# A change to a kernel

A Trainium2 kernel in Tile. Each change is traced through the code before it is run; then its result is given, and at the end why.

## The inputs

From the reference program:

~~~python
D_MODEL = 1024
BATCH = 1
SEQ = 1024
DEPTH = 1
PLE_DIM = 256
ATT_HEADS = 8
ATT_KV_HEADS = 2
HEAD_DIM = 64
ATT_WIDTH = ATT_HEADS * HEAD_DIM
KV_WIDTH = ATT_KV_HEADS * HEAD_DIM
WINDOW = 128
BLOCK_Q = 128
ROPE_THETA = 10000.0
RWKV_HEADS = 8
RWKV_HEAD = 64
RWKV_WIDTH = RWKV_HEADS * RWKV_HEAD
DECAY_LORA = 64
AAA_LORA = 64
GATE_LORA = 128
RWKV_GN_EPS = 64e-5
ATT_COLS = ATT_WIDTH + 2 * KV_WIDTH
SHIFT_COLS = 3 * RWKV_WIDTH + DECAY_LORA + AAA_LORA + GATE_LORA
GATE_COLS = 2 * D_MODEL
IN_WIDTH = ATT_COLS + SHIFT_COLS + GATE_COLS
N_GROUPS = 4
EXPERTS_PER_GROUP = 8
N_EXPERTS = N_GROUPS * EXPERTS_PER_GROUP
TOP_K = 2
D_EXPERT = 512
MOE_BLOCK = 256
NORM_EPS = 1e-6
NEG_INF = -1e30
kernel_name = "hybrid_swa_rwkv7_hiermoe_block"
~~~

The reference program's inputs, by name, type and shape:

~~~text
x: float32 [1, 1024, 1024]
p: float32 [1, 1, 1024, 256]
positions: int32 [1, 1024]
ln_mix: float32 [1, 1024]
w_in: float32 [1, 1024, 4608]
mu_shift: float32 [1, 1792]
w0: float32 [1, 512]
w_decay_up: float32 [1, 64, 512]
a0: float32 [1, 512]
w_aaa_up: float32 [1, 64, 512]
w_gate_up: float32 [1, 128, 512]
k_k: float32 [1, 512]
k_a: float32 [1, 512]
r_k: float32 [1, 512]
ln_x_w: float32 [1, 512]
ln_x_b: float32 [1, 512]
sinks: float32 [1, 8]
w_branch_att: float32 [1, 512, 1024]
w_branch_rwkv: float32 [1, 512, 1024]
w_out: float32 [1, 1024, 1024]
ln_moe: float32 [1, 1024]
w_group: float32 [1, 1024, 4]
b_group: float32 [1, 4]
w_expert: float32 [1, 1024, 32]
b_expert: float32 [1, 32]
w_gate_e: float32 [1, 32, 1024, 512]
w_up_e: float32 [1, 32, 1024, 512]
w_down_e: float32 [1, 32, 512, 1024]
ln_ple: float32 [1, 1024]
w_ple_gate: float32 [1, 1024, 1024]
w_ple_proj: float32 [1, 256, 1024]
ln_final: float32 [1024]
~~~

## The kernel

This version passes the check below. Parts that the changes do not touch are left out, as marked.

~~~python
import math
from contextlib import ExitStack
from itertools import chain
import concourse.bass as bass
import concourse.tile as tile
from concourse import mybir
from concourse._compat import with_exitstack
F32 = mybir.dt.float32
F32R = mybir.dt.float32r
I32 = mybir.dt.int32
U32 = mybir.dt.uint32
AF = mybir.ActivationFunctionType
ALU = mybir.AluOpType
AX = mybir.AxisListType
PSUM = bass.MemoryType.PSUM
DRAM = bass.MemoryType.DRAM
S = 1024
D = 1024
# ... lines 19 to 25 stand in the diff
VEC = {}
_o = 0
for _n, _c in (("ln_mix", 8), ("mu", 14), ("a0", 4), ("k_k", 4), ("k_a", 4), ("r_k", 4),
               ("ln_x_w", 4), ("ln_x_b", 4), ("ln_ple", 8), ("ln_moe", 8)):
    VEC[_n] = slice(_o, _o + _c)
    _o += _c
# ... lines 32 to 34 left out
for _n, _c in (("ident", 128), ("msk", 128), ("offm", 64), ("offt", 64), ("dm", 64), ("ind2", 2), ("i16", 256), ("tri", 128),
               ("bones", 128), ("band", 256), ("invf", 32)):
    CA[_n] = slice(_o, _o + _c)
    _o += _c
NCA = _o
CB = {}
_o = 0
for _n, _c in (("ident", 128), ("stri", 128), ("ones", 128), ("iota", 128), ("tok", 8),
               ("desc4", 4), ("desc8", 8), ("ecap", 10), ("jrow", NOV)):
    CB[_n] = slice(_o, _o + _c)
    _o += _c
NCB = _o
def _splits(c, bits, n):
    out = []
    for _ in range(n):
# ... lines 50 to 52 left out
        out.append(p)
        c -= p
    return out
class Kern:
    def __init__(self, tc, a):
        self.tc, self.nc, self.a = tc, tc.nc, a
    def mm(self, out, l, r, start=True, stop=True, skip=False):
        return self.nc.tensor.matmul(out, l, r, start=start, stop=stop, skip_group_check=skip)
# ... lines 61 to 63 left out
    def ptile(self, tag="w", bufs=None):
        return self.ps.tile([128, 512], F32, name="ps_" + tag, tag="py" if tag == "mm2" else tag, bufs=bufs or self.psb[tag])
    def blk(self, z, name, dt=F32):
        pool, n = self.big[z]
        return pool.tile([128, 4096], dt, name=name, tag="b" + z, bufs=n)
    def split_into(self, hi, lo, raw):
        self.nc.scalar.activation(hi, raw, AF.Copy)
        self.nc.vector.tensor_sub(lo, raw, hi.bitcast(F32))
    def split(self, raw, n, tag, bufs=2, shape=None):
        nc = self.nc
        shp = list(raw.shape)
        wh = self.wp.tile(shp, F32R, name=tag + "h", tag=tag + "h", bufs=bufs)
        wl = self.wp.tile(shp, F32R, name=tag + "l", tag=tag + "l", bufs=bufs)
        nc.scalar.activation(wh, raw, AF.Copy)
        nc.vector.tensor_sub(wl, raw, wh.bitcast(F32))
        return wh, wl
    def stage_a_load(self, xp):
        self.xs = []
        for t in range(8):
            x = xp.tile([128, D], F32, name="x", bufs=8)
            self.nc.sync.dma_start(x, self.a["x"][t * 128:(t + 1) * 128, :])
            self.xs.append(x)
    def stage_a(self, xp, hh, hl, hf):
# ... lines 87 to 91 left out
        sl = slice(hf * 512, hf * 512 + 512)
        for k in range(8):
# ... lines 94 to 97 left out
            nc.scalar.activation(hh[k][:, sl], p, AF.Copy, scale=g)
            nc.vector.scalar_tensor_tensor(hl[k][:, sl], p, g, hh[k][:, sl].bitcast(F32),
                                           op0=ALU.mult, op1=ALU.subtract)
    def gemm_steps(self, p, wh, wl, hh, hl, hf, nk):
        sl = slice(hf * 512, hf * 512 + 512)
        for k in range(nk):
            self.mm(p, wh[:, k, :], hh[k][:, sl], start=(k == 0), stop=False)
            self.mm(p, wh[:, k, :], hl[k][:, sl], start=False, stop=False)
            self.mm(p, wl[:, k, :], hh[k][:, sl], start=False, stop=(k == nk - 1))
            yield
    def chunk_gemm(self, wh, wl, hh, hl, hf, nk=8, tag="mm"):
        p = self.ptile(tag)
        for _ in self.gemm_steps(p, wh, wl, hh, hl, hf, nk):
            pass
        return p
    def w_cols(self, w, c0, n=128, nk=8):
        raw = self.wp.tile([128, 8, 128], F32, name="raw", tag="raw", bufs=2)
        v = raw[:, :nk, :n]
        self.nc.sync.dma_start(v, w.rearrange("(k p) n -> p k n", p=128)[:, :, c0:c0 + n])
        return v
    def w_chunks(self, w, c0, c1, nk=8):
        for c in range(c0 // 128, c1 // 128):
            wh, wl = self.split(self.w_cols(w, c * 128, nk=nk), 128, "w")
            yield c, wh, wl
    def stage_b_rwkv(self, hh, hl):
        nc = self.nc
        for c, wh, wl in self.w_chunks(self.a["w_in"], 768, 2560):
# ... lines 125 to 127 left out
            for hf in range(2):
                p = self.chunk_gemm(wh, wl, hh, hl, hf)
                t1 = self.ep.tile([128, 512], F32, name="t1", tag="ep", bufs=3)
                nc.scalar.activation(t1, p, AF.Copy, scale=om)
# ... lines 132 to 140 left out
    def qkv_out(self, c, hf, p):
        t1 = self.ep.tile([128, 512], F32, name="t1", tag="ep", bufs=3)
        self.nc.scalar.activation(t1, p, AF.Copy)
        self.nc.sync.dma_start(self.qkvd[c, :, hf * 512:hf * 512 + 512], t1)
    def stage_b_qkv(self, hh, hl, c0):
        for c, wh, wl in self.w_chunks(self.a["w_in"], c0 * 128, 768):
            for hf in range(2):
                self.qkv_out(c, hf, self.chunk_gemm(wh, wl, hh, hl, hf))
    def stage_b_gates(self, hh, hl):
# ... lines 150 to 152 left out
        for c in range(20, 36):
            wh, wl = nxt
            if c + 1 < 36:
                nxt = get(c + 1)
            for hf in range(2):
                p = self.ptile("mm")
                yield from self.gemm_steps(p, wh, wl, hh, hl, hf, 8)
                t1 = self.ep.tile([128, 512], F32, name="t1", tag="ep", bufs=3)
                nc.scalar.activation(t1, p, AF.Tanh, scale=0.5)
                nc.vector.tensor_scalar(t1, t1, 0.5, 0.5, op0=ALU.mult, op1=ALU.add)
                nc.sync.dma_start(self.gT[c - 20, :, hf * 512:hf * 512 + 512], t1)
    def fill(self, n):
        for _ in range(n):
            next(self.filler, None)
    def rope_tables(self, pool):
# ... lines 168 to 170 left out
        pi = pool.tile([128, 8], I32, name="pos_i")
# ... lines 172 to 178 left out
        nc.vector.tensor_tensor(r, pf[:, :, None].to_broadcast([128, 8, 32]),
                                invf[:, None, :].to_broadcast([128, 8, 32]), op=ALU.mult)
# ... lines 181 to 197 left out
    def att_block(self, n, ap):
        nc = self.nc
        cs = self.cos_sin
        tok = slice(n * 128, n * 128 + 128)
        cos = cs[:, n, 0, :]
        def rope(p, nh, dst_add):
# ... lines 204 to 206 left out
            nc.vector.tensor_tensor(ra, v, cos[:, None, None, :].to_broadcast([128, nh, 2, 32]), op=ALU.mult)
            for s in range(2):
                nc.vector.tensor_tensor(rb[:, :, s, :], v[:, :, 1 - s, :],
                                        cs[:, n, 1 + s, None, :].to_broadcast([128, nh, 32]), op=ALU.mult)
# ... lines 211 to 223 left out
        def kadd(ra, rb):
            f = lambda t: t.rearrange("p h s f -> p h (s f)")[:, :, None, :].to_broadcast([128, 2, 2, 64])
            nc.vector.tensor_add(kr, f(ra), f(rb))
        rope(pk[:, 0:128], 2, kadd)
        V = ap.tile([128, 128], F32, name="V", bufs=3)
        nc.scalar.activation(V, pk[:, 128:256], AF.Copy)
# ... lines 230 to 233 left out
        nc.scalar.activation(qT.rearrange("p a b -> p (a b)"), pt, AF.Copy)
# ... lines 235 to 245 left out
        for jj in range(2):
            for par in range(2):
                ps = self.ptile("c")
                rows = slice(par * 64, par * 64 + 64)
                pv = ps.rearrange("p (j k) -> p j k", j=2)[:, :, :nk]
                for j2 in range(2):
                    j = jj * 2 + j2
                    for hi, b in enumerate(halves):
                        self.mm(pv[:, j2, hi * 128:(hi + 1) * 128], qT[rows, j, :], self.kvs[n - 1 + b][0][rows, jj, :])
                dst = sm[:, jj * 2:jj * 2 + 2, par, :nk]
                nc.vector.scalar_tensor_tensor(dst, pv, 0.125, band[:, None, :].to_broadcast([128, 2, nk]),
                                               op0=ALU.mult, op1=ALU.add)
                nc.vector.tensor_reduce(mx.rearrange("p (a b) -> p a b", b=2)[:, jj * 2:jj * 2 + 2, par], dst,
                                        op=ALU.max, axis=AX.X)
# ... lines 260 to 271 left out
        py = self.ptile("py")
# ... lines 273 to 275 left out
        for j in range(4):
            pp = self.ptile("w")
            for par in range(2):
                for hi in range(len(halves)):
                    self.tr(pp[:, par * nk + hi * 128:par * nk + hi * 128 + 128],
                            sm[:, j, par, hi * 128:(hi + 1) * 128])
            PT = ap.tile([128, 512], F32, name="PT", bufs=2)
            if j % 2:
                nc.scalar.activation(PT[:, :2 * nk], pp[:, :2 * nk], AF.Copy)
            else:
                nc.vector.tensor_copy(PT[:, :2 * nk], pp[:, :2 * nk])
            g = j // 2
            for par in range(2):
                for hi, b in enumerate(halves):
                    self.mm(py[par * 64:par * 64 + 64, j * 128:(j + 1) * 128],
                            self.kvs[n - 1 + b][1][:, g * 64:(g + 1) * 64],
                            PT[:, par * nk + hi * 128:par * nk + hi * 128 + 128],
                            start=(hi == 0), stop=(hi == len(halves) - 1))
        yT = ap.tile([128, 4, 128], F32, name="yT", bufs=1)
        nc.scalar.activation(yT.rearrange("p a b -> p (a b)"), py, AF.Copy)
        nc.sync.dma_start(self.yaT.rearrange("c p t -> p c t")[:, :, tok], yT)
    def rwkv_front(self, b, rp):
        nc = self.nc
        st = {}
        tok = slice(b * 128, b * 128 + 128)
# ... lines 301 to 318 left out
        nc.scalar.activation(flat(sg), p, AF.Tanh, scale=0.5)
# ... lines 320 to 332 left out
        nc.scalar.activation(ei, pv, AF.Exp, scale=-1.0)
# ... lines 334 to 358 left out
        nc.scalar.activation(flat(na), flat(na), AF.Identity, scale=-0.5, bias=self.mhalf)
# ... lines 360 to 483 left out
    def rwkv_chunk(self, b, c, st, nxt, rp):
# ... lines 485 to 487 left out
            st["py"] = [self.ptile("py") for _ in range(2)]
# ... lines 489 to 511 left out
        last = b == 7 and c == 1
# ... lines 513 to 530 left out
    def rwkv_out(self, b, st, rp):
# ... lines 532 to 537 left out
        for par in range(2):
            nc.vector.tensor_reduce(s2[:, :, par], fy[par], op=ALU.add, axis=AX.X)
        nc.vector.tensor_scalar(st8, st8, -1.0 / 64, None, op0=ALU.mult)
        for par in range(2):
            nc.vector.tensor_tensor(yc[:, :, par, :], fy[par], s2[:, :, par, None].to_broadcast([128, 4, 64]), op=ALU.add)
# ... lines 543 to 546 left out
        nc.vector.tensor_reduce(vr, sq.rearrange("p a q v -> p (a q) v"), op=ALU.add, axis=AX.X)
        nc.vector.tensor_scalar(vr, vr, 1.0 / 64, 64e-5, op0=ALU.mult, op1=ALU.add)
        vr = self.rsqrt(rp, vr, "gn")
        nc.vector.tensor_tensor(ycf, ycf, vr[:, :, None].to_broadcast([128, 8, 64]), op=ALU.mult)
# ... lines 551 to 554 left out
        for j in range(4):
            nc.scalar.activation(yT[:, j, :], p[:, j * 128:(j + 1) * 128], AF.Identity,
                                 scale=self.vec[:, VEC["ln_x_w"]][:, j:j + 1],
# ... lines 558 to 565 left out
        st = sts[b]
# ... lines 567 to 579 left out
        st = sts[0] = self.rwkv_front(0, rp)
# ... lines 581 to 603 left out
    def mixer_consts_late(self):
        nc, a = self.nc, self.a
        nc.sync.dma_start(self.ca, a["ca"])
        nc.sync.dma_start(self.sinks, a["sinks"][None, :].to_broadcast([128, 8]))
# ... lines 608 to 618 left out
    def common(self, ctx):
        nc, tc = self.nc, self.tc
        gp = ctx.enter_context(tc.tile_pool(name="glob", bufs=1))
# ... lines 622 to 628 left out
        dp = ctx.enter_context(tc.tile_pool(name="dram", bufs=1, space=DRAM))
# ... lines 630 to 637 left out
        self.x2d = dp.tile([S, D], F32, name="x2d")
        self.h2d = dp.tile([S, D], F32, name="h2d")
        self.yb = dp.tile([2 * S, D], F32, name="yb")
        self.ovt = dp.tile([NOV * CAP, 4], F32, name="ovt")
        self.ps = ctx.enter_context(tc.tile_pool(name="ps", bufs=1, space=PSUM))
        self.psb = {"mm": 2, "w": 2, "c": 2, "py": 2, "mm2": 2}
    def mixer(self):
# ... lines 645 to 647 left out
        self.wp = self.c_w.enter_context(tc.tile_pool(name="wp", bufs=1, **R))
        self.ep = self.c_w.enter_context(tc.tile_pool(name="ep", bufs=1, **R))
        c_m = ExitStack()
        self.mixer_consts(c_m.enter_context(tc.tile_pool(name="mc", bufs=1, **R)))
        ks = lambda t: [t[k // 4][:, (k % 4) * S:(k % 4 + 1) * S] for k in range(8)]
        hh = ks([self.blk("0", f"hh{i}", F32R) for i in range(2)])
        hl = ks([self.blk("0", f"hl{i}", F32R) for i in range(2)])
        with tc.tile_pool(name="xp", bufs=1) as xp:
            self.stage_a_load(xp)
            w = [(c, *self.split(self.w_cols(self.a["w_in"], c * 128), 128, "w")) for c in range(2)]
            for hf in range(2):
                self.stage_a(xp, hh, hl, hf)
                for c, wh, wl in w:
                    self.qkv_out(c, hf, self.chunk_gemm(wh, wl, hh, hl, hf))
            self.mixer_consts_late()
        with tc.tile_pool(name="qk", bufs=1) as ap:
            self.stage_b_qkv(hh, hl, 2)
# ... lines 665 to 669 left out
            self.stage_b_rwkv(hh, hl)
        with tc.tile_pool(name="rp", bufs=1) as rp:
            sts = {}
            self.filler = chain(self.stage_b_gates(hh, hl), self.lazy(self.branch_a))
# ... lines 674 to 676 left out
            for _ in self.filler:
                pass
        c_m.close()
    @staticmethod
    def lazy(f):
        yield from f()
    def load_y(self, z, src, name):
        hi, lo = self.blk(z, name + "h", F32R), self.blk(z, name + "l", F32R)
        for c in range(4):
            for h in range(2):
                sl = slice(c * S + h * 512, c * S + h * 512 + 512)
                t = self.ep.tile([128, 512], F32, name="ysp", tag="ep", bufs=3)
                self.nc.sync.dma_start(t, src[c, :, h * 512:h * 512 + 512])
                self.split_into(hi[:, sl], lo[:, sl], t)
        return tuple([t[:, c * S:c * S + S] for c in range(4)] for t in (hi, lo))
    def branch(self, name, y, br, emit, tags):
        nc = self.nc
        n = 0
        for c2 in range(4):
            raw = self.wp.tile([128, 4, 256], F32, name="raw", tag="raw", bufs=2)
            nc.sync.dma_start(raw, self.a[name].rearrange("(k p) n -> p k n", p=128)[:, :, c2 * 256:c2 * 256 + 256])
            wh, wl = self.split(raw, 256, "w")
            for i in range(2):
                c = 2 * c2 + i
                cs = slice(i * 128, i * 128 + 128)
                for h in range(2):
# ... lines 703 to 706 left out
                    yield from self.gemm_steps(p, wh[:, :, cs], wl[:, :, cs], *y, h, 4)
                    emit(c, h, g, p)
    def branch_a(self):
# ... lines 710 to 713 left out
        yield from self.branch("w_branch_att", y, 0, emit, ("mm",))
    def branch_b(self):
        y = self.load_y("1", self.yrT, "yb")
        self.mhi = [self.blk("12"[h], f"mhi{h}", F32R) for h in range(2)]
        self.mlo = [self.blk("0", f"mlo{h}", F32R) for h in range(2)]
        nc = self.nc
        def emit(c, h, g, p):
            sl = slice(c * 512, c * 512 + 512)
# ... lines 722 to 726 left out
        for _ in self.branch("w_branch_rwkv", y, 1, emit, ("mm", "c")):
            pass
    def load_wo(self):
        his, los = [], []
        v = self.a["w_out"].rearrange("(k p) n -> p k n", p=128)
        for q, z in enumerate("02"):
            lo, hi = self.blk(z, f"wol{q}", F32R), self.blk(z, f"woh{q}", F32R)
            for k in range(4):
                sl = slice(k * D, k * D + D)
                raw = self.wp.tile([128, D], F32, name="raw", tag="raw", bufs=2)
                self.nc.sync.dma_start(raw, v[:, 4 * q + k, :])
                self.split_into(hi[:, sl], lo[:, sl], raw)
                los.append(lo[:, sl])
                his.append(hi[:, sl])
        return his, los
    def rms_rstd(self, pool, x, tag, junk=None):
        nc = self.nc
        jk = junk if junk is not None else pool.tile([128, D], F32, name="jk", tag="jk", bufs=1)
        m = pool.tile([128, 1], F32, name=tag + "m", tag=tag + "m", bufs=4)
        nc.scalar.activation(jk, x, AF.Square, accum_out=m)
        nc.vector.tensor_scalar(m, m, 1.0 / D, 1e-6, op0=ALU.mult, op1=ALU.add)
        return self.rsqrt(pool, m, tag)
    def rsqrt(self, pool, m, tag, bufs=2):
# ... lines 750 to 753 left out
        ri = r.bitcast(I32)
        nc.vector.tensor_scalar(ri, m.bitcast(I32), 1, None, op0=ALU.arith_shift_right)
        nc.vector.tensor_scalar(ri, ri, -1.0, 1597463007.0, op0=ALU.mult, op1=ALU.add)
        for _ in range(3):
# ... lines 758 to 761 left out
    def w_out(self, pool, w, rt):
        nc, a = self.nc, self.a
        wh, wl = w
        tags = ("mm", "c")
        prev = None
        for i in range(NT):
            tok = slice(i * 128, i * 128 + 128)
            x = pool.tile([128, D], F32, name="x2", bufs=3)
# ... lines 770 to 772 left out
            for n in range(2):
                sl = slice(n * 512, n * 512 + 512)
                p = self.ptile(tags[n])
                for k in range(8):
                    ms = slice(k * 512 + (i % 4) * 128, k * 512 + (i % 4) * 128 + 128)
                    self.mm(p, mh[:, ms], wh[k][:, sl], start=(k == 0), stop=False)
                    self.mm(p, mh[:, ms], wl[k][:, sl], start=False, stop=False)
                    self.mm(p, ml[:, ms], wh[k][:, sl], start=False, stop=(k == 7))
# ... lines 781 to 788 left out
                    prev = i, x, self.route_norm(pool, i, x, sq), self.ptile("py")
        for q in range(2):
            self.route_logits(pool, rt, *prev, q)
    def route_consts(self, pool, keep):
        nc, a = self.nc, self.a
        self.cb = pool.tile([128, NCB], F32, name="cb")
        nc.scalar.dma_start(self.cb, a["cb"])
        self.lnm = pool.tile([128, D], F32, name="lnm")
        nc.scalar.dma_start(self.lnm, a["ln_moe"][None, :].to_broadcast([128, D]))
# ... lines 798 to 800 left out
        nc.vector.tensor_tensor(self.wr, self.wr, self.vec[:, VEC["ln_moe"]][:, :, None].to_broadcast([128, 8, 36]),
                                op=ALU.mult)
        self.br = pool.tile([128, 36], F32, name="br")
        nc.scalar.dma_start(self.br[:, 0:4], a["b_group"][None, :].to_broadcast([128, 4]))
        nc.scalar.dma_start(self.br[:, 4:36], a["b_expert"][None, :].to_broadcast([128, 32]))
        self.M = keep.tile([128, NT, 2, 32], F32, name="M")
        self.pk = keep.tile([128, NT, 2], F32, name="pk")
        self.C = pool.tile([128, NT + 1, 32], F32, name="C")
        nc.vector.memset(self.C[:, 0], 0.0)
        self.val = keep.tile([128, NT, 2, 4], F32, name="val")
        nc.vector.memset(self.val, 0.0)
        tok = self.cb[:, CB["tok"]]
# ... lines 813 to 818 stand in the diff
        m = pool.tile([128, 1], F32, name="rmm", bufs=2)
        V.tensor_add(m, sq[:, 0:1], sq[:, 1:2])
        V.tensor_scalar(m, m, 1.0 / D, 1e-6, op0=ALU.mult, op1=ALU.add)
        r = self.rsqrt(pool, m, "rm")
        h = pool.tile([128, D], F32, name="h2", bufs=2)
        V.scalar_tensor_tensor(h, x, r, self.lnm, op0=ALU.mult, op1=ALU.mult)
        nc.sync.dma_start(self.h2d[i * 128:i * 128 + 128, :], h)
        return r
    def route_logits(self, pool, rt, i, x, r, pl, q):
# ... lines 828 to 832 left out
        nc.scalar.activation(hT.rearrange("p a b -> p (a b)"), p, AF.Copy)
# ... lines 834 to 837 left out
    def route_tile(self, rt, i, r, pl):
        nc, V, cb = self.nc, self.nc.vector, self.cb
        cnt = [0]
        def t(*shape):
            cnt[0] += 1
            return rt.tile([128] + list(shape), F32, name=f"ro{cnt[0]}", bufs=2)
        L = t(36)
        V.scalar_tensor_tensor(L, pl[:, 0:36], r, self.br, op0=ALU.mult, op1=ALU.add)
        def first_max(oh, src, n):
            mx, v, vm = t(1), t(n), t(1)
            V.tensor_reduce(mx, src, op=ALU.max, axis=AX.X)
            V.scalar_tensor_tensor(v, src, mx, cb[:, CB[f"desc{n}"]], op0=ALU.is_equal, op1=ALU.mult)
            V.tensor_reduce(vm, v, op=ALU.max, axis=AX.X)
# ... lines 851 to 856 left out
        V.tensor_scalar(dg, G, gm, None, op0=ALU.subtract)
        nc.scalar.activation(dg, dg, AF.Exp, accum_out=rc[:, 0:1])
        es4, es, es2 = t(4, 8), t(8), t(8)
        V.tensor_tensor(es4, EL, ohg[:, :, None].to_broadcast([128, 4, 8]), op=ALU.mult)
        V.tensor_reduce(es, es4.rearrange("p g e -> p e g"), op=ALU.add, axis=AX.X)
# ... lines 862 to 865 left out
        V.tensor_tensor(M.rearrange("p k (g e) -> p k g e", g=4), oh[:, :, None, :].to_broadcast([128, 2, 4, 8]),
                        ohg[:, None, :, None].to_broadcast([128, 2, 4, 8]), op=ALU.mult)
# ... lines 868 to 870 left out
        self.mm(p, cb[:, CB["stri"]], M12, start=(i == 0), stop=(i == 0), skip=True)
        if i:
            self.mm(p, cb[:, CB["ones"]], self.C[:, i], start=False, skip=True)
        V.tensor_add(self.C[:, i + 1], self.C[:, i], M12)
# ... lines 875 to 882 left out
        V.tensor_tensor(vm, M[:, :, None, :].to_broadcast([128, 2, 3, 32]),
                        val[:, :, 0:3, None].to_broadcast([128, 2, 3, 32]), op=ALU.mult)
        V.tensor_tensor(mp, M, p[:, None, :].to_broadcast([128, 2, 32]), op=ALU.mult)
        pk = self.pk[:, i]
        V.tensor_reduce(pk, mp, op=ALU.add, axis=AX.X)
        for k in range(2):
            so = rt.tile([128, CAP], F32, name="so", bufs=3)
            V.tensor_scalar(so, cb[:, CB["iota"]][:, :CAP], pk[:, k:k + 1], None, op0=ALU.is_equal)
            self.mm(self.slots[:CAP, :96].rearrange("p (q e) -> p q e", q=3), so, vm[:, k],
                    start=False, stop=(i == NT - 1 and k == 1), skip=True)
    def route(self, pool, keep):
        nc, V, cb = self.nc, self.nc.vector, self.cb
        cnt = [0]
        def t(*shape):
            cnt[0] += 1
            return pool.tile([128] + list(shape), F32, name=f"rf{cnt[0]}")
        BIG = 1e6
        tt, tmp = t(96)[:CAP], t(64)[:CAP]
        V.tensor_copy(tt, self.slots[:CAP, :96])
        idx = keep.tile([128, 64], I32, name="idx")[:CAP]
        V.tensor_scalar(tmp, tt[:, 0:64], 0.0, BIG, op0=ALU.is_equal, op1=ALU.mult)
        V.scalar_tensor_tensor(idx, tt[:, 0:64], -1.0, tmp, op0=ALU.add, op1=ALU.add)
# ... lines 905 to 917 stand in the diff
            if nt[1] is None or nt[0] + n > D:
                nt[:] = 0, mo.tile([128, D], F32, name="ovt", tag="y", bufs=3)
            v = nt[1][:, nt[0]:nt[0] + n]
# ... lines 921 to 955 stand in the diff
        self.nc.gpsimd.indirect_dma_start(out=xg, out_offset=None, in_=self.h2d[:, :],
                                          in_offset=bass.IndirectOffsetOnAxis(ap=gidx, axis=0),
                                          bounds_check=S - 1, oob_is_err=False)
    def expert_rows(self, mo, xg):
        nc = self.nc
        xh = self.xt(mo, "xh")[:, :8 * CAP].rearrange("p (k t) -> p k t", k=8)
        xl = self.xt(mo, "xl")[:, :8 * CAP].rearrange("p (k t) -> p k t", k=8)
        for q in range(2):
            p = self.ptile("c")
            for k in range(4):
                c = (4 * q + k) * 128
                self.tr(p[:, k * CAP:(k + 1) * CAP], xg[:, c:c + 128])
            f = lambda t: t[:, 4 * q:4 * q + 4, :].rearrange("p a b -> p (a b)")
            p = p[:, :4 * CAP]
# ... lines 970 to 978 stand in the diff
        for q in range(2):
            self.nc.sync.dma_start(raw[:, q * h:q * h + h, :], v[:, q * h:q * h + h, :])
        return [raw]
    def pieces(self, mo, raw, n):
        nc = self.nc
# ... lines 984 to 991 stand in the diff
                yield k0 * st + i, wh[:, i, :], wl[:, i, :]
    def expert_in(self, mo, x, w):
        xh, xl = x
        p = self.ptile("mm")[:CAP]
        for k, wh, wl in self.pieces(mo, w, DE):
            self.mm(p, xh[:, k, :], wh, start=(k == 0), stop=False)
            self.mm(p, xh[:, k, :], wl, start=False, stop=False)
            self.mm(p, xl[:, k, :], wh, start=False, stop=(k == 7))
# ... lines 1000 to 1008 left out
    def expert_down(self, mo, sg, w, sidx, sw):
# ... lines 1010 to 1015 left out
        hl = mo.tile([128, 4, CAP], F32R, name="hl", bufs=2)
        fl = lambda t: t.rearrange("p a b -> p (a b)")
        nc.scalar.activation(fl(hh), p, AF.Copy)
        nc.vector.tensor_sub(fl(hl), p, fl(hh).bitcast(F32))
        pd = [self.ptile("py")[:CAP] for _ in range(2)]
        for k, wh, wl in self.pieces(mo, w, D):
            for n in range(2):
                sl = slice(n * 512, n * 512 + 512)
                self.mm(pd[n], hh[:, k, :], wh[:, sl], start=(k == 0), stop=False)
                self.mm(pd[n], hh[:, k, :], wl[:, sl], start=False, stop=False)
                self.mm(pd[n], hl[:, k, :], wh[:, sl], start=False, stop=(k == 3))
        y = mo.tile([128, D], F32, name="y", tag="y", bufs=3)[:CAP]
        nc.scalar.activation(y[:, 0:512], pd[0], AF.Copy, scale=sw)
        nc.vector.tensor_scalar(y[:, 512:1024], pd[1], sw, None, op0=ALU.mult)
        nc.gpsimd.indirect_dma_start(out=self.yb[:, :], out_offset=bass.IndirectOffsetOnAxis(ap=sidx, axis=0),
                                     in_=y, in_offset=None, bounds_check=2 * S - 1, oob_is_err=False)
    def overflow(self, mo, ov):
        nc, tc, a = self.nc, self.tc, self.a
# ... lines 1034 to 1039 stand in the diff
            nc.vector.memset(init, 1e6)
            nc.sync.dma_start(self.ovt.rearrange("(j p) q -> p j q", p=CAP), init)
            for i in range(2 * NT):
                nc.gpsimd.indirect_dma_start(
                    out=self.ovt[:, :], out_offset=bass.IndirectOffsetOnAxis(ap=self.ovi[:, i:i + 1], axis=0),
                    in_=val[:, i, :], in_offset=None, bounds_check=NOV * CAP - 1, oob_is_err=False)
            with tc.For_i(0, nov) as j:
                tab = ov.tile([CAP, 4], F32, name="ovtab")
                nc.sync.dma_start(tab, self.ovt[bass.ds(j * CAP, CAP), :])
                ti = ov.tile([CAP, 4], I32, name="ovti")
                nc.vector.tensor_scalar(ti, tab, -1.0, None, op0=ALU.add)
                ev = nc.sync.value_load(self.ej[0:1, bass.ds(j, 1)], min_val=0, max_val=NE - 1)
                def raw(n):
                    w = a[n][bass.ds(ev, 1)].rearrange("a k n -> (a k) n")
# ... lines 1054 to 1060 stand in the diff
                x = self.expert_rows(mo, xg)
                sg = self.expert_gate(mo, x, raw("w_gate_e"))
                self.expert_up(mo, x, raw("w_up_e"), sg)
                self.expert_down(mo, sg, raw("w_down_e"), ti[:, 0:1], tab[:, 2:3])
    def moe(self, mo, keep):
        nc, tc, a = self.nc, self.tc, self.a
        wg, wu, wd = (a[n] for n in ("w_gate_e", "w_up_e", "w_down_e"))
# ... lines 1068 to 1074 stand in the diff
            return raws.pop(0)
        xgs = [t[:CAP] for t in self.xgs]
        def gath(e):
            if e < NE:
# ... lines 1079 to 1090 stand in the diff
            if e >= EPLE:
                next(ple, None)
            if e + 1 < NE:
                x = self.expert_rows(mo, xgs[(e + 1) % 3])
                gath(e + 4)
# ... lines 1096 to 1106 stand in the diff
        wr, pr = raw[:, 0:2048].rearrange("p (k n) -> p k n", k=2), raw[:, 2048:4096].rearrange("p (t n) -> p t n", t=8)
        nc.sync.dma_start(wr, a["w_ple_proj"].rearrange("(k p) n -> p k n", p=128))
        nc.sync.dma_start(pr, a["p"].rearrange("(t p) n -> p t n", p=128))
        for _ in range(4):
            yield
        wb, pb = self.blk("1", "wpp", F32R), self.blk("1", "pT", F32R)
        hi, lo, th, tl = (t[:, i * 2048:i * 2048 + 2048] for t in (wb, pb) for i in range(2))
        for k in range(2):
            sl = slice(k * D, k * D + D)
            self.split_into(hi[:, sl], lo[:, sl], wr[:, k, :])
        yield
        for hf in range(2):
            for k in range(2):
                p = self.ptile("c")
                for i in range(4):
                    self.tr(p[:, i * 128:(i + 1) * 128], pr[:, 4 * hf + i, k * 128:(k + 1) * 128])
                sl = slice(k * S + hf * 512, k * S + hf * 512 + 512)
                nc.scalar.activation(th[:, sl], p, AF.Copy)
                nc.vector.tensor_sub(tl[:, sl], p, th[:, sl].bitcast(F32))
            yield
        self.ple = th, tl, hi, lo
        obs = [self.blk(z, "ppo") for z in "10"]
        self.pps = [obs[i // 4][:, i % 4 * D:i % 4 * D + D] for i in range(NT)]
        for i in range(NT):
            for n in range(2):
                self.ple_proj(i, n)
                yield
    def ple_proj(self, i, n):
        th, tl, wh, wl = self.ple
        p = self.ptile("c")
        for k in range(2):
            t = slice(k * S + i * 128, k * S + i * 128 + 128)
            w = slice(k * D + n * 512, k * D + n * 512 + 512)
            self.mm(p, th[:, t], wh[:, w], start=(k == 0), stop=False)
            self.mm(p, th[:, t], wl[:, w], start=False, stop=False)
            self.mm(p, tl[:, t], wh[:, w], start=False, stop=(k == 1))
        self.nc.scalar.activation(self.pps[i][:, n * 512:n * 512 + 512], p, AF.Copy, scale=0.5)
    def tail_front(self, pool, mo, i):
        nc = self.nc
        tok = slice(i * 128, i * 128 + 128)
        x = self.xgs[i % 3]
        th, tl = self.xt(mo, "xh"), self.xt(mo, "xl")
# ... lines 1149 to 1155 stand in the diff
            p = self.ptile("w")
            for k in range(4):
                c = (4 * q + k) * 128
                self.tr(p[:, k * 128:(k + 1) * 128], x[:, c:c + 128])
            nc.scalar.activation(th[:, sl], p, AF.Copy)
            nc.vector.tensor_sub(tl[:, sl], p, th[:, sl].bitcast(F32))
            nc.scalar.activation(y[:, 0], x[:, sl], AF.Square, accum_out=m[:, q:q + 1])
        ms = pool.tile([128, 1], F32, name="rpm", bufs=2)
# ... lines 1164 to 1183 stand in the diff
            nc.vector.tensor_add(x[:, sl], x[:, sl], sg)
            nc.scalar.activation(sg, x[:, sl], AF.Square, accum_out=m[:, n:n + 1])
        ms = pool.tile([128, 1], F32, name="rfm", bufs=2)
        nc.vector.tensor_add(ms, m[:, 0:1], m[:, 1:2])
        nc.vector.tensor_scalar(ms, ms, 1.0 / D, 1e-6, op0=ALU.mult, op1=ALU.add)
        r = self.rsqrt(pool, ms, "rf")
        for n in range(2):
            sl = slice(n * 512, n * 512 + 512)
            nc.vector.scalar_tensor_tensor(x[:, sl], x[:, sl], r, lnf[:, sl], op0=ALU.mult, op1=ALU.mult)
        nc.sync.dma_start(out[tok, :], x)
# ... lines 1194 to 1220 stand in the diff
        for i in range(NT):
# ... lines 1222 to 1228 stand in the diff
        tc = self.tc
        with ExitStack() as ctx:
            self.common(ctx)
            self.big = {"0": (ctx.enter_context(tc.tile_pool(name="big0", bufs=1, side="right")), 4)}
            self.mixer()
            self.post_mixer(out)
    def post_mixer(self, out):
        tc, nc = self.tc, self.nc
        self.nraw = 0
        with ExitStack() as ctx:
            keep = ctx.enter_context(tc.tile_pool(name="keep", bufs=1))
            self.big["1"] = (ctx.enter_context(tc.tile_pool(name="big1", bufs=1)), 3)
            with tc.tile_pool(name="rt", bufs=1) as rt:
                self.route_consts(rt, keep)
                self.ident = keep.tile([128, 128], F32, name="identk")
                nc.vector.tensor_copy(self.ident, self.cb[:, CB["ident"]])
                with tc.tile_pool(name="big2", bufs=1) as b2:
                    self.big["2"] = (b2, 3)
# ... lines 1247 to 1249 left out
                    with tc.tile_pool(name="op", bufs=1, side="right") as op:
                        self.w_out(op, w, rt)
                xp = ctx.enter_context(tc.tile_pool(name="xgp", bufs=1, side="right"))
                self.xgs = [xp.tile([128, D], F32, name=f"xg{i}") for i in range(3)]
                for t in self.xgs:
                    nc.gpsimd.memset(t[:CAP], 0.0)
                with tc.tile_pool(name="ro", bufs=1) as ro:
                    self.route(ro, keep)
            mo = ctx.enter_context(tc.tile_pool(name="mo", bufs=1, side="right"))
            self.moe(mo, keep)
            with tc.tile_pool(name="tail", bufs=1) as tp:
                self.tail(tp, mo, out)
def host_consts():
# ... lines 1263 to 1267 left out
    pp = p % 64
    ca[:, CA["msk"]] = np.concatenate([pp[:, None] < t[None], pp[:, None] <= t[None]], 1)
    q = pp[:, None] // 16
# ... lines 1271 to 1276 left out
    same = (p[:, None] // 64) == (p[None] // 64)
    c0 = -0.5 * math.exp(-0.5)
    ca[:, CA["tri"]] = np.where(same, np.where(pp[:, None] <= pp[None], c0 * 0.5, -c0 * 0.5), 0.0)
# ... lines 1280 to 1283 left out
    cb = np.zeros((128, NCB), np.float32)
    cb[:, CB["ident"]] = np.eye(128)
    cb[:, CB["stri"]] = p[:, None] < p[None]
    cb[:, CB["ones"]] = 1.0
    cb[:, CB["iota"]] = p[None]
    cb[:, CB["tok"]] = p[:, None] + 128 * np.arange(8)[None]
    cb[:, CB["desc4"]] = 4.0 - np.arange(4)[None]
    cb[:, CB["desc8"]] = 8.0 - np.arange(8)[None]
    cb[:, CB["ecap"]] = float(CAP) * (1 + np.arange(10))[None]
    cb[:, CB["jrow"]] = np.arange(NOV)[None]
    return ca, cb
def host_arrays(inputs):
# ... lines 1296 to 1302 left out
    for n in VEC:
        v = g("mu_shift" if n == "mu" else n)[0]
        cols.append(v.reshape(-1, 128).T)
# ... lines 1306 to 1311 left out
    a["ca"], a["cb"] = host_consts()
    return a
INS = ["x", "p", "positions", "vec", "ca", "cb", "w_in", "w0", "w_decay_up", "w_aaa_up", "w_gate_up", "sinks",
# ... lines 1315 to 1318 left out
def kernel(**inputs):
# ... lines 1320 to 1327 left out
    out = nc.dram_tensor("out_0_dram", (1, S, D), F32, kind="ExternalOutput").ap()
# ... lines 1329 to 1332 left out
~~~

## The check

Each version is built for the chip and then run in the instruction-level simulator with its race detector on. The run must end, and the outputs must be finite and agree with the reference within bounds. A version can fail by a data race, a semaphore race, a deadlock, NaN or inf, wrong values, a read of memory that it has not written, or a refusal by the build. The simulator fills memory that was never written with NaN and refuses most reads of bytes that still belong to an earlier tile. Tile gives a tile its slot at its first write; tiles of one tag take their slots in the order in which the code first writes them, while other ready work may be reordered; a deadlock over slots is found when the kernel is built. The race detector takes semaphore waits and drains, with what follows from them, as order. Queue order serves between TensorE's matmuls and transposes, except in the row-tile case below; on another engine it does not order a compute instruction's write after an earlier compute instruction's read, whatever the distance. It also counts as data races, when nothing orders them, two engines on one PSUM bank and 32-partition quadrant, reads included; two matmuls from different row tiles of one tiling mode into one bank and quadrant; and two Pool instructions in which different Q7 cores both read or both write the same 16 partitions, the cores being counted from each operand's start partition. A wait on an engine's compute instruction covers its earlier compute instructions. Most reads of SBUF or PSUM bytes last written under another tensor's name are refused, padding included.

## Change 1, to the kernel above

~~~diff
--- before.py
+++ after.py
@@ -19,7 +19,7 @@
 NT = 8
 NE = 32
 CAP = 96
-NRAW1, EPLE, EOV = 37, 8, 20
+NRAW1, EPLE = 37, 8
 NOV = 22
 F_FR, F_PR, F_CH, F_INV = 2, 1, 2, 2
 DE = 512
@@ -813,6 +813,8 @@
         for k in range(2):
             nc.vector.tensor_scalar(self.val[:, :, k, 0], tok, 2.0, float(k + 1), op0=ALU.mult, op1=ALU.add)
             nc.vector.tensor_scalar(self.val[:, :, k, 1], tok, 1.0, None, op0=ALU.add)
+        self.jrow = keep.tile([128, NOV], F32, name="jrow")
+        nc.vector.tensor_copy(self.jrow, self.cb[:, CB["jrow"]])
         self.slots = self.ptile("py")
     def route_norm(self, pool, i, x, sq):
         nc, V = self.nc, self.nc.vector
@@ -905,13 +907,21 @@
         self.sidx, self.gidx = idx[:, 0:32], idx[:, 32:64]
         self.sw = keep.tile([128, 32], F32, name="sw")[:CAP]
         V.tensor_copy(self.sw, tt[:, 64:96])
-        self.count = keep.tile([128, 32], F32, name="count")
-        V.tensor_copy(self.count, self.C[:, NT])
-    def overflow_tables(self, mo):
+        pc = self.ptile()[:, 0:32]
+        self.mm(pc, cb[:, CB["ones"]], self.C[:, NT])
+        count, cmp, n = t(32), t(32, 10), t(1)
+        V.tensor_copy(count, pc)
+        V.tensor_tensor(cmp, count[:, :, None].to_broadcast([128, 32, 10]),
+                        cb[:, CB["ecap"]][:, None, :].to_broadcast([128, 32, 10]), op=ALU.is_gt)
+        self.nb = keep.tile([128, 32], F32, name="nb")
+        V.tensor_reduce(self.nb, cmp, op=ALU.add, axis=AX.X)
+        V.tensor_reduce(n, self.nb, op=ALU.add, axis=AX.X)
+        self.nover = keep.tile([128, 1], I32, name="nover")
+        V.tensor_copy(self.nover, n)
+    def overflow_tables(self, mo, ov):
         V = self.nc.vector
-        self.ej = mo.tile([128, NOV], I32, name="ej")
-        self.nover = mo.tile([128, 1], I32, name="nover")
-        self.ovi = mo.tile([128, 2 * NT], I32, name="ovi")
+        self.ej = ov.tile([128, NOV], I32, name="ej")
+        self.ovi = ov.tile([128, 2 * NT], I32, name="ovi")
         nt = [0, None]
         def t(*shape):
             n = math.prod(shape)
@@ -921,35 +931,27 @@
             nt[0] += n
             return v.rearrange("p (a b) -> p a b", a=shape[0]) if len(shape) == 2 else v
         BIG = 1e6
-        cmp, je, cb = t(32, 10), t(NOV, 32), t(NCB)
-        self.nc.sync.dma_start(cb, self.a["cb"])
-        pc = self.ptile("c")[:, 0:32]
-        self.mm(pc, cb[:, CB["ones"]], self.count)
-        count, nb, ost, ej, og, under = t(32), t(32), t(32), t(NOV), t(2 * NT), t(2 * NT)
-        V.tensor_copy(count, pc)
-        V.tensor_tensor(cmp, count[:, :, None].to_broadcast([128, 32, 10]),
-                        cb[:, CB["ecap"]][:, None, :].to_broadcast([128, 32, 10]), op=ALU.is_gt)
-        V.tensor_reduce(nb, cmp, op=ALU.add, axis=AX.X)
-        cur = t(32)
+        nb, cur = self.nb, t(32)
         V.tensor_copy(cur, nb)
         for sft in (1, 2, 4, 8, 16):
             nx = t(32)
             V.tensor_copy(nx[:, :sft], cur[:, :sft])
             V.tensor_add(nx[:, sft:], cur[:, sft:], cur[:, :32 - sft])
             cur = nx
+        ost, og, under, ej = t(32), t(2 * NT), t(2 * NT), t(NOV)
         V.tensor_sub(ost, cur, nb)
-        V.tensor_tensor(je, cb[:, CB["jrow"]][:, :, None].to_broadcast([128, NOV, 32]),
-                        cur[:, None, :].to_broadcast([128, NOV, 32]), op=ALU.is_ge)
-        V.tensor_reduce(ej, je, op=ALU.add, axis=AX.X)
-        V.tensor_scalar(ej, ej, 31.0, None, op0=ALU.min)
-        V.tensor_copy(self.ej, ej)
-        V.tensor_copy(self.nover, cur[:, 31:32])
         pk, mp = self.pk.rearrange("p t k -> p (t k)"), t(2 * NT, 32)
         V.tensor_tensor(mp, self.M.rearrange("p t k e -> p (t k) e"), ost[:, None, :].to_broadcast([128, 2 * NT, 32]), op=ALU.mult)
         V.tensor_reduce(og, mp, op=ALU.add, axis=AX.X)
         V.scalar_tensor_tensor(og, og, float(CAP), pk, op0=ALU.mult, op1=ALU.add)
         V.tensor_scalar(under, pk, float(CAP), BIG, op0=ALU.is_lt, op1=ALU.mult)
         V.scalar_tensor_tensor(self.ovi, og, -float(CAP), under, op0=ALU.add, op1=ALU.add)
+        je = t(NOV, 32)
+        V.tensor_tensor(je, self.jrow[:, :, None].to_broadcast([128, NOV, 32]),
+                        cur[:, None, :].to_broadcast([128, NOV, 32]), op=ALU.is_ge)
+        V.tensor_reduce(ej, je, op=ALU.add, axis=AX.X)
+        V.tensor_scalar(ej, ej, 31.0, None, op0=ALU.min)
+        V.tensor_copy(self.ej, ej)
     def xt(self, mo, n):
         return mo.tile([128, 1024], F32R, name=n, tag=n, bufs=2)
     def gather(self, xg, gidx):
@@ -970,9 +972,14 @@
             nc.scalar.activation(f(xh), p, AF.Copy)
             nc.vector.tensor_sub(f(xl), p, f(xh).bitcast(F32))
         return xh, xl
+    @staticmethod
+    def raw_pool(n):
+        if n < 8:
+            return "1110000x"[n]
+        return "0" if n % 7 > 2 or n >= NRAW1 else "1"
     def expert_raw(self, w):
         n = w.shape[1]
-        raw = self.blk("1110000"[self.nraw % 7] if self.nraw < NRAW1 else "0", "mraw").rearrange("p (k n) -> p k n", n=n)
+        raw = self.blk(self.raw_pool(self.nraw), "mraw").rearrange("p (k n) -> p k n", n=n)
         self.nraw += 1
         v = w.rearrange("(k p) n -> p k n", p=128)
         h = v.shape[1] // 2
@@ -984,8 +991,8 @@
         st = 1024 // n
         src = (r[:, k0:k0 + st, :] for r in raw for k0 in range(0, r.shape[1], st))
         for k0, r in enumerate(src):
-            wh = mo.tile([128, st, n], F32R, name="wh", tag="mwh", bufs=4)
-            wl = mo.tile([128, st, n], F32R, name="wl", tag="mwl", bufs=4)
+            wh = mo.tile([128, st, n], F32R, name="wh", tag="mwh", bufs=3)
+            wl = mo.tile([128, st, n], F32R, name="wl", tag="mwl", bufs=3)
             nc.scalar.activation(wh, r, AF.Copy)
             nc.vector.tensor_sub(wl, r, wh.bitcast(F32))
             for i in range(st):
@@ -1034,6 +1041,7 @@
         val = self.val.rearrange("p t k q -> p (t k) q")
         nov = nc.values_load(self.nover[0:1, 0:1], min_val=0, max_val=NOV - 1)
         with tc.If(nov > 0):
+            self.overflow_tables(mo, ov)
             xg = mo.tile([128, D], F32, name="ovxg", tag="y", bufs=3)[:CAP]
             nc.vector.memset(xg, 0.0)
             init = mo.tile([CAP, NOV, 4], F32, name="ovinit", tag="y", bufs=3)
@@ -1054,7 +1062,7 @@
                     v = w.rearrange("(k p) n -> p k n", p=128)
                     st = 1024 // v.shape[2]
                     for k in range(0, v.shape[1], st):
-                        t = mo.tile([128, 1024], F32, name="ovraw", tag="pgr", bufs=2).rearrange("p (k n) -> p k n", k=st)
+                        t = mo.tile([128, 1024], F32, name="ovraw", tag="y", bufs=3).rearrange("p (k n) -> p k n", k=st)
                         nc.sync.dma_start(t, v[:, k:k + st, :])
                         yield t
                 self.gather(xg, ti[:, 1:2])
@@ -1068,7 +1076,8 @@
         order = [wg[0]]
         for e in range(NE):
             order += [wu[e]] + ([wg[e + 1]] if e + 1 < NE else []) + [wd[e]]
-        raws = [self.expert_raw(w) for w in order[:7]]
+        self.big["x"] = mo, 1
+        raws = [self.expert_raw(w) for w in order[:8]]
         def raw():
             if self.nraw < len(order):
                 raws.append(self.expert_raw(order[self.nraw]))
@@ -1079,12 +1088,12 @@
                 self.gather(xgs[e % 3], self.gidx[:, e:e + 1])
         for e in range(3):
             gath(e)
+        with tc.tile_pool(name="ov", bufs=1) as ov:
+            self.overflow(mo, ov)
         x = self.expert_rows(mo, xgs[0])
         gath(3)
         sg = self.expert_gate(mo, x, raw())
         for e in range(NE):
-            if e == EOV:
-                self.overflow_tables(mo)
             self.expert_up(mo, x, raw(), sg)
             if e == EPLE:
                 ple = self.ple_in()
@@ -1096,11 +1105,8 @@
                 nsg = self.expert_gate(mo, x, raw())
             self.expert_down(mo, sg, raw(), self.sidx[:, e:e + 1], self.sw[:, e:e + 1])
             sg = nsg
-        for _ in chain(ple, self.load_pg(mo)):
+        for _ in ple:
             pass
-        self.load_x3(0)
-        with tc.tile_pool(name="ov", bufs=1) as ov:
-            self.overflow(mo, ov)
     def ple_in(self):
         nc, a = self.nc, self.a
         raw = self.blk("1", "ppr")
@@ -1149,7 +1155,7 @@
         m = pool.tile([128, 2], F32, name="rpm2", bufs=2)
         for q in range(2):
             sl = slice(q * 512, q * 512 + 512)
-            y = mo.tile([128, 2, 512], F32, name="yin", tag="mwl", bufs=4)
+            y = mo.tile([128, 2, 512], F32, name="yin", tag="mwl", bufs=3)
             nc.sync.dma_start(y, self.yb.rearrange("(t k) d -> t k d", k=2)[tok, :, sl])
             nc.vector.tensor_add(x[:, sl], x[:, sl], y[:, 0])
             nc.vector.tensor_add(x[:, sl], x[:, sl], y[:, 1])
@@ -1164,20 +1170,19 @@
         nc.vector.tensor_add(ms, m[:, 0:1], m[:, 1:2])
         nc.vector.tensor_scalar(ms, ms, 4.0 / D, 4e-6, op0=ALU.mult, op1=ALU.add)
         return x, th, tl, self.rsqrt(pool, ms, "rp")
-    def tail_back(self, pool, mo, i, w, lnf, xt, pp, out):
+    def tail_back(self, pool, mo, i, lnf, xt, pp, out):
         nc = self.nc
         tok = slice(i * 128, i * 128 + 128)
         x, th, tl, r = xt
-        wh, wl = w
         m = pool.tile([128, 2], F32, name="rfm2", bufs=2)
         for n, tag in enumerate(("mm", "py")):
             sl = slice(n * 512, n * 512 + 512)
             p = self.ptile(tag)
-            for k in range(8):
+            for j, (k, wh, wl) in enumerate(self.pg):
                 ks = slice(k * 128, k * 128 + 128)
-                self.mm(p, th[:, ks], wh[k][:, sl], start=(k == 0), stop=False)
-                self.mm(p, th[:, ks], wl[k][:, sl], start=False, stop=False)
-                self.mm(p, tl[:, ks], wh[k][:, sl], start=False, stop=(k == 7))
+                self.mm(p, th[:, ks], wh[:, sl], start=(j == 0), stop=False)
+                self.mm(p, th[:, ks], wl[:, sl], start=False, stop=False)
+                self.mm(p, tl[:, ks], wh[:, sl], start=False, stop=(j == 7))
             sg = mo.tile([128, 512], F32, name="psg", tag="sg", bufs=2)
             nc.scalar.activation(sg, p, AF.Tanh, scale=r)
             nc.vector.scalar_tensor_tensor(sg, sg, 1.0, pp[:, sl], op0=ALU.add, op1=ALU.mult)
@@ -1194,27 +1199,30 @@
     def load_pg(self, mo):
         nc = self.nc
         v = self.a["w_ple_gate"].rearrange("(k p) n -> p k n", p=128)
-        self.pg = ([], [])
-        raws = []
-        for k in range(10):
-            if k < 8:
-                raws.append(mo.tile([128, D], F32, name="pgr", bufs=2))
-                nc.sync.dma_start(raws[k], v[:, k, :])
-            if k < 2:
-                continue
-            k -= 2
-            if k % 4 == 0:
-                hi, lo = (self.blk("01"[k // 4], f"pg{n}{k}", F32R) for n in "hl")
-            sl = slice(k % 4 * D, k % 4 * D + D)
+        self.pg = []
+        raws = {}
+        st = self.blk("x", "pgr")
+        KS = [4, 5, 6, 7, 0, 1, 2, 3]
+        def load(n):
+            raws[n] = st[:, n % 4 * D:n % 4 * D + D]
+            nc.sync.dma_start(raws[n], v[:, KS[n], :])
+        for n in range(4):
+            load(n)
+        for n, k in enumerate(KS):
+            if n % 4 == 0:
+                hi, lo = (self.blk("10"[n // 4], f"pg{c}{k}", F32R) for c in "hl")
+            sl = slice(n % 4 * D, n % 4 * D + D)
             g = self.vec[:, VEC["ln_ple"]][:, k:k + 1]
-            nc.scalar.activation(hi[:, sl], raws[k], AF.Copy, scale=g)
-            nc.vector.scalar_tensor_tensor(lo[:, sl], raws[k], g, hi[:, sl].bitcast(F32),
+            nc.scalar.activation(hi[:, sl], raws[n], AF.Copy, scale=g)
+            nc.vector.scalar_tensor_tensor(lo[:, sl], raws[n], g, hi[:, sl].bitcast(F32),
                                            op0=ALU.mult, op1=ALU.subtract)
-            self.pg[0].append(hi[:, sl])
-            self.pg[1].append(lo[:, sl])
-            yield
+            if n < 4:
+                load(n + 4)
+            self.pg.append((k, hi[:, sl], lo[:, sl]))
     def tail(self, pool, mo, out):
         nc, a = self.nc, self.a
+        self.load_x3(0)
+        self.load_pg(mo)
         lnf = mo.tile([128, D], F32, name="lnf", tag="y", bufs=3)
         fr = {0: self.tail_front(pool, mo, 0)}
         nc.sync.dma_start(lnf, a["ln_final"][None, :].to_broadcast([128, D]))
@@ -1222,7 +1230,7 @@
             if i + 1 < NT:
                 self.load_x3(i + 1)
                 fr[i + 1] = self.tail_front(pool, mo, i + 1)
-            self.tail_back(pool, mo, i, self.pg, lnf, fr.pop(i), self.pps[i], out)
+            self.tail_back(pool, mo, i, lnf, fr.pop(i), self.pps[i], out)
     def load_x3(self, i):
         self.nc.sync.dma_start(self.xgs[i % 3], self.x2d[i * 128:i * 128 + 128, :])
     def run(self, out):
~~~

### Trace

1. The diff, hunk by hunk.
 - Constants: `EOV` removed.
 - `route_consts`: new `self.jrow` in `keep`, copied from `self.cb`.
 - `route`: count matmul in PSUM tag `w`, `nb` and `nover` in `keep`, `count`, `cmp`, `n` in `ro`.
 - `overflow_tables`: `ej`, `ovi` move to pool `ov`; scratch from tag `y`; `cb` reload gone.
 - `raw_pool`/`expert_raw`: raw 7 goes to a new block `x`, the rest to `b0`/`b1`.
 - `pieces`: `mwh`/`mwl` from 4 to 3 slots; `yin` likewise.
 - `overflow`: tables built inside the `If`; `ovraw` moves from `pgr` to tag `y`.
 - `moe`: `big["x"] = mo, 1`; prefetch of 8 raws instead of 7; overflow moves before the expert loop; `load_pg` leaves `moe`.
 - `tail_back`/`load_pg`/`tail`: `pg` becomes a list of (k, hi, lo), order 4..7, 0..3, staged in `bx`.

2. Space. In `mo`, `bx` adds 4096*4 = 16384 bytes. Removed: `pgr` 2*4096 = 8192, one slot each of `mwh` and `mwl` 8192, and `ej`, `nover`, `ovi` 96+32+64 = 192. So `mo` shrinks by 192. `keep` gains `jrow` 96 and `nover` 32 (`nb` replaces `count`), 128 in all. At the tail the sum is 64 bytes lower. With `ov` open it is 160 - 192 + 128 = 96 bytes higher than the old `ov` stage, but the tail pool has at least four named statistics at 2 slots of 32 bytes plus the rsqrt tiles, more than `ov`'s 224. The `w_out` stage total cannot be formed; its growth is 128 bytes.

3. New tables. `self.jrow` is written by VectorE from `cb` before any use. `pc = self.ptile()[:, 0:32]` is fully written by a matmul with start=True, then copied. `ones` times `C[:, NT]` gives the same count as before, now inside `rt`, where `self.cb` is alive. `nover` converts a small whole number to int32, the sum of `nb`, equal to the old `cur[:, 31]`. Closed.

4. Scratch in `overflow_tables`. Columns: cur 32, five nx 160, ost 32, og 16, under 16, ej 22 = 278; mp 512 makes 790; je 704 would pass 1024, so a second `y` tile opens. Then `ovxg` takes the third slot and `ovinit` waits for one of the two scratch tiles, whose last readers precede it. In the loop `ovxg` holds one slot, leaving two for `ovraw` and `y`; `ovraw` pieces are freed by their splits. No cycle.

5. Raw slots. `order` has 96 entries: 0 = wg0, 1+3e = wu_e, 2+3e = wg_(e+1), 3+3e = wd_e. Now `raw()` at pop k pushes raw k+8; before it pushed k+7. First trips: raws 0,1,2 in `b1`, 3..6 in `b0`, 7 in `bx`. Pop 0 pushes 8 into `b1` (after raw 0), pop 1 pushes 9, pop 2 pushes 10 into `b0`, which needs raw 3 read. Raw 3's readers come later in the code, but they are ready work that nothing of raw 10 blocks. Does this stay true once `n >= NRAW1` puts everything in `b0`? From raw 41 on, while only raws use `b0`, raw n needs raw n-4 read, while n is pushed at pop n-8: the code runs further ahead of the four slots than before.

6. Another tile shares `b0`: `obs = [self.blk(z, "ppo") for z in "10"]`. The second `ppo` is first written by `ple_proj(4, 0)`. The generator gets one `next(ple, None)` per expert from e = 8. Calls 1 to 4 (e = 8..11) end at the four yields, call 5 (e = 12) splits, calls 6 and 7 (e = 13, 14) transpose, and call 8 (e = 15) runs `ple_proj(0, 0)`. Call 8+m runs (m//2, m%2). So `ple_proj(4, 0)` falls at e = 23 and `ple_proj(4, 1)` at e = 24.

7. State at e = 23. `expert_up` makes pop 1+3*23 = 70, which pushes raw 78. Within tag `b0` first writes follow code order, so raws 75..78 precede `ppo`. With four slots, raw 78 needs raw 74 fully read, and `ppo` needs raw 75 read. Raw 74 = 2+3*24 = wg25; raw 75 = 3+3*24 = wd24.

8. What does reading wg25 need? `pieces` with n = 512 has st = 2, hence four pieces, each with an `mwh` and an `mwl` tile. With 3 slots the fourth split waits for a matmul of `expert_gate` for expert 25 to release the first piece. That matmul reads `xh` from `expert_rows` of expert 25, called at e = 24 after `next(ple, None)`.

9. What does `expert_rows` need? `p = self.ptile("c")`, tag `c`, two slots. The code order of `c` tiles is: P(4,0) at e = 23, rows 24 q0 and q1, P(4,1) at e = 24, rows 25 q0 and q1. P(4,0) is evacuated only by `activation(self.pps[i]..., p, ...)` into the second `ppo`, which has no slot yet, so it keeps one `c` slot. Rows 24 pass through the other. P(4,1) then takes that one, and its evacuation writes columns 512.. of the same `ppo` block. Both `c` slots are held.

10. The cycle closes: `ppo` waits for raws 75..78 to be placed and one freed; raw 78 waits for the last piece of wg25; that piece waits for a gate-25 matmul; the matmul waits for rows 25; rows 25 waits for a `c` slot; both `c` slots wait for `ppo`. Reordering other ready work cannot help, since each link is a data dependency, a slot, or the first-write order of one tag.

11. The same count on the old numbers tests the model. Pop 70 pushed 77, so slots held 74..77 and `ppo` needed only wg25 read. With 4 `mwh`/`mwl` slots all four pieces of wg25 could be split with no gate-25 matmul, once up-24, which does not need rows 25, had drained. So wg25 was released, `ppo` got its slot, and both `c` tiles drained. Either altered number, 8 raws ahead or 3 piece slots, breaks that.

12. Could `b0` differ in the new code? `return "0" if n % 7 > 2 or n >= NRAW1 else "1"` sends 75..78 to `b0`; pool `x` is used only at n = 7; `big["0"]` still has 4 slots. Nothing relieves it.

13. Remaining places. In `b1`, `wpp` at e = 12 and `pT` at e = 13 take the slots of raws 35 and 36, popped at e = 11, while `ppr` is live; no cycle. `load_pg`: `bx` is free after raw 7; `load(n + 4)` overwrites quarter n after its two readers, which the tile dependencies order. `b1` and `b0` each supply two blocks beside a live `ppo`. The matmul order j with matching k keeps start and stop right.

14. Weighing: tables, scratch, space and tail close. The slot cycle among `b0`, `mwh`/`mwl` and PSUM tag `c` at e = 23 to 24 depends on no data and would be found while the kernel is built, before any value is computed. The forecast is a deadlock over slots.

Verdict before the run: it deadlocks (chance of passing: 5 in 100).

### Result

The version deadlocked.

~~~text
DeadlockException: Deadlock detected!
Tile pgh4_15381 (needed by I-15383, InstActivation from kernel.py::1216) is waiting for a slot of tag 'b1' of pool 'big1' (bufs=3); all of that tag's slots are held by pT_11952, ppo_12495, wpp_11951.
Tile wh_14160 (needed by I-14162, InstActivation from kernel.py::996) is waiting for a slot of tag 'mwh' of pool 'mo' (bufs=3); all of that tag's slots are held by wh_14130, wh_14140, wh_14150.
Tile ps_c_14109 (needed by I-14110, InstMatmult from kernel.py::63) is waiting for a slot of tag 'c' of pool 'ps' (bufs=2); all of that tag's slots are held by ps_c_13921, ps_c_14099.
Tile mraw_13876 (needed by I-13877, InstDMACopy from kernel.py::987) is waiting for a slot of tag 'b0' of pool 'big0' (bufs=4); all of that tag's slots are held by mraw_13638, mraw_13698, mraw_13770, mraw_13816.
If the tiles on a line above must be live at the same time, raise bufs= for their tag or give some of them another tag.
  line 1337, in kernel: with tile.TileContext(nc) as tc:
~~~

## Trying a fix

Step 10 found this cycle: mraw_13876 is raw 78, wh_14160 the last piece of wg25, ps_c_14109 rows 25; ps_c_13921 and ps_c_14099 are P(4,0) and P(4,1). pgh4_15381 only waits behind them. The second ppo must leave b0; bx can take it if pgr moves to b0.

~~~diff
--- before.py
+++ after.py
@@ -1132,5 +1132,5 @@
             yield
         self.ple = th, tl, hi, lo
-        obs = [self.blk(z, "ppo") for z in "10"]
+        obs = [self.blk(z, "ppo") for z in "1x"]
         self.pps = [obs[i // 4][:, i % 4 * D:i % 4 * D + D] for i in range(NT)]
         for i in range(NT):
@@ -1202,5 +1202,5 @@
         self.pg = []
         raws = {}
-        st = self.blk("x", "pgr")
+        st = self.blk("0", "pgr")
         KS = [4, 5, 6, 7, 0, 1, 2, 3]
         def load(n):
~~~

The second ppo needs only raw 7 read, so P(4,0) and P(4,1) drain and every b0 wait points at earlier code. pgr follows raw 95 in b0, and hi and lo make three of four slots; b1 frees wpp and pT. All blocks have 16384 bytes, so space is unchanged. A space excess, or a race in the earlier overflow or the tail that the deadlock hid, is the remaining risk. Chance of passing: 84 in 100.

The patched version passed the check.

The run confirms that freeing `b0` of the second `ppo` lets the build finish, and no second fault shows; the patched version was not run on a chip. The patch cures the fault for the check. It gives up the early staging of `pgr` in `bx`: `pgr` now needs raw 92 read. "The second ppo must leave b0" is too strong: keeping a `b0` slot free of raws would also supply it. "Every b0 wait points at earlier code" is false: raw 78 is first written at e = 23 and still waits for the splits of raw 74, which stand later, at e = 24. That wait is harmless in the patched version, because those splits and the matmuls of gate 25 no longer need anything queued behind raw 78.

## Why change 1 failed

The deciding rule comes from the stated check: slots go out at first write, in code order within a tag, so a tile waits for those queued before it even if its own data is ready. Before the change, raws 7 ahead and four piece slots together protected the second `ppo`: the raw that it waited for could be split without a gate-25 matmul. In `bx` its slot waits only for raw 7, long since read.

On a chip. The build stops while the instructions are being ordered, so no program exists and nothing reaches a chip.

The trace in hindsight. The forecast was right. Steps 7 to 10 decided it, and the message matches them at `b0`, `mwh` and `c`, though it does not name the second `ppo`: the `wh` ids 14130, 14140, 14150, 14160 lie ten apart, which fits two tiles, two splits and six matmuls per gate piece.
One slip: step 5's "3+3e = wd_e" fails for the last expert. No `wg` follows it, so `wd[31]` is entry 95 of 96, not 96; the entries used at e = 23 are unaffected.
Step 11 recounts correctly: with four piece slots but raws 8 ahead, `ppo` needs `wd[24]` read, whose pieces queue behind gate 25. Neither single-number variant was run.
The space doubt of step 2 is settled by the patched version, which passed with the same block sizes. Its tail passed too, but with `pgr` staged in `b0`.

To carry over. When a prefetch is deepened or piece slots are cut, take each other tile sharing the prefetch's tag and list what must be read before it gets its slot; then check whether that read needs, directly or through other tiles, a slot (here of PSUM) that the tile's own producer holds.
